# A change to a kernel

A Trainium2 kernel in raw Bass. Each change is traced through the code before it is run; then its result is given, and at the end why.

## The inputs

From the reference program:

~~~python
D_MODEL = 1024
BATCH = 1
SEQ = 512
DEPTH = 1
HEAD_DIM = 64
SB_WIDTH = D_MODEL // 2
N_HEADS_SB = SB_WIDTH // HEAD_DIM
DSA_WIDTH = D_MODEL // 2
N_HEADS_DSA = DSA_WIDTH // HEAD_DIM
KV_DIM = HEAD_DIM
IDX_HEADS = 8
IDX_DIM = 64
INDEX_TOPK_MAX = 256
BLOCK_Q = 128
REL_BUCKETS = 32
REL_MAX_DIST = 128
N_EXPERTS = 16
N_GROUPS = 4
EXPERTS_PER_GROUP = N_EXPERTS // N_GROUPS
TOP_K = 2
D_EXPERT = D_MODEL // 2
N_MOD = 6
EPS = 1e-6
IN_SIZES = [SB_WIDTH, SB_WIDTH, SB_WIDTH,
            DSA_WIDTH, KV_DIM, KV_DIM,
            IDX_HEADS * IDX_DIM, IDX_DIM, IDX_HEADS,
            D_MODEL, D_MODEL]
N_IN = int(sum(IN_SIZES))
IN_OFFSETS = [int(o) for o in np.cumsum(IN_SIZES)[:-1]]
kernel_name = "hybrid_stickbreak_dsa_grouped_moe_adaln"
_drawn_inputs = setup_inputs
def setup_inputs(seed: int = 0) -> dict:
    key = jax.random.key(seed)
    ks = jax.random.split(key, 20)
    f32 = jnp.float32
    nrm = lambda k, shape, s: jax.random.normal(k, shape, f32) * s
    return {
        "x": nrm(ks[0], (BATCH, SEQ, D_MODEL), 1.0),
        "c": nrm(ks[1], (BATCH, D_MODEL), 1.0),
        "w_ada": nrm(ks[2], (DEPTH, D_MODEL, N_MOD * D_MODEL), 0.5 * D_MODEL ** -0.5),
        "b_ada": nrm(ks[3], (DEPTH, N_MOD * D_MODEL), 0.02),
        "norm1_g": 1.0 + nrm(ks[4], (DEPTH, D_MODEL), 0.02),
        "w_in": nrm(ks[5], (DEPTH, D_MODEL, N_IN), D_MODEL ** -0.5),
        "q_norm_g": 1.0 + nrm(ks[6], (DEPTH, HEAD_DIM), 0.02),
        "k_norm_g": 1.0 + nrm(ks[7], (DEPTH, KV_DIM), 0.02),
        "rel_bias": nrm(ks[8], (REL_BUCKETS, N_HEADS_DSA), 0.5),
        "w_o_a": nrm(ks[9], (DEPTH, SB_WIDTH, D_MODEL), SB_WIDTH ** -0.5),
        "w_o_b": nrm(ks[10], (DEPTH, DSA_WIDTH, D_MODEL), DSA_WIDTH ** -0.5),
        "w_out": nrm(ks[11], (DEPTH, D_MODEL, D_MODEL), D_MODEL ** -0.5),
        "norm2_g": 1.0 + nrm(ks[12], (DEPTH, D_MODEL), 0.02),
        "router_w": nrm(ks[13], (D_MODEL, N_EXPERTS), D_MODEL ** -0.5),
        "router_b": nrm(ks[14], (N_EXPERTS,), 0.01),
        "w_gate": nrm(ks[15], (DEPTH, N_EXPERTS, D_MODEL, D_EXPERT), D_MODEL ** -0.5),
        "w_up": nrm(ks[16], (DEPTH, N_EXPERTS, D_MODEL, D_EXPERT), D_MODEL ** -0.5),
        "w_down": nrm(ks[17], (DEPTH, N_EXPERTS, D_EXPERT, D_MODEL), D_EXPERT ** -0.5),
    }
def setup_inputs(seed=0):
    import zlib
    import numpy as np
    out = dict(_drawn_inputs(seed))
    spreads = {}
    factors = {'norm1_g': 5.329,
     'q_norm_g': 8.0,
     'k_norm_g': 8.0,
     'rel_bias': 3.441,
     'norm2_g': 3.106,
     'router_b': 3.045}
    for name, (base, spread) in spreads.items():
        noise = np.random.default_rng([zlib.crc32(name.encode()), seed]).standard_normal(out[name].shape)
        drawn = base * np.exp(spread * noise) if base else spread * noise
        out[name] = __import__('jax').numpy.asarray(drawn.astype(out[name].dtype))
    for name, factor in factors.items():
        out[name] = (out[name] * factor).astype(out[name].dtype)
    return out
~~~

## The kernel

This version passes the check below. Parts that the changes do not touch are left out, as marked.

~~~python
from contextlib import ExitStack
import numpy as np
import concourse.bass as bass
from concourse import mybir
F32 = mybir.dt.float32
F32R = mybir.dt.float32r
BF16 = mybir.dt.bfloat16
I32 = mybir.dt.int32
ALU = mybir.AluOpType
ACT = mybir.ActivationFunctionType
AX = mybir.AxisListType
P = 128
D = 1024
S = 512
KD = D // P
NT = S // P
# ... lines 17 to 20 left out
N_EXP = 16
GROUPS = 4
EPG = N_EXP // GROUPS
# ... lines 24 to 32 left out
PASSES = S // P
# ... lines 34 to 39 left out
C_GB = C_GA + D
RAW = 4
# ... lines 42 to 48 stand in the diff
    exact = BUCKETS // 2
    f = np.maximum(dist, 1).astype(np.float32)
# ... lines 51 to 54 left out
def hybrid_layer(nc, x, c, w_ada, b_ada, norm1_g, w_in, q_norm_g, k_norm_g, rel_bias, w_o_a, w_o_b,
# ... lines 56 to 60 left out
    def at(name, shape, dt, kb):
        assert BASE + kb * 1024 + int(np.prod(shape[1:])) * (2 if dt == BF16 else 4) <= 229368
        return nc.alloc_sbuf_tensor_at(name, [P] + shape, dt, offset=BASE + int(kb * 1024))
    raw = [at(f"raw{i}", [CH], F32, 8 * i) for i in range(RAW)]
    w_hi = [at(f"w_hi{i}", [CH], F32R, 32 + 16 * i) for i in range(SPL)]
    w_lo = [at(f"w_lo{i}", [CH], F32R, 40 + 16 * i) for i in range(SPL)]
# ... lines 67 to 70 left out
    xres = at("xres", [NT, D], F32, 112)
# ... lines 72 to 113 left out
    g2row = at("g2row", [D], F32, 152)
    h2T = at("h2T", [KD, S], F32, 182)
    NG = NT * GROUPS
    r_gt = at("r_gt", [NG, EPG, EPG], F32, 132)
    r_ge = at("r_ge", [NG, EPG, EPG], F32, 133)
    r_top = at("r_top", [NG, EPG], F32, 134)
    r_pr = at("r_pr", [NG, EPG], F32, 134.5)
# ... lines 121 to 143 stand in the diff
        n = int(np.prod(shape)) * (2 if dt == BF16 else 4)
        small[0] = kb + (n + 31) // 32 * 32 / 1024
        return at(name, shape, dt, kb)
    ident = tiny("ident", [P])
    ones = tiny("ones", [P])
    negones = tiny("negones", [P])
    negtri = tiny("negtri", [P])
    before = tiny("before", [P])
# ... lines 152 to 154 left out
    iota = tiny("iota", [P])
# ... lines 156 to 158 left out
    rw = tiny("rw", [KD, N_EXP])
    rb = tiny("rb", [N_EXP])
    epsc = tiny("epsc", [1])
    wi = tiny("wi", [NT, HEADS])
    st = tiny("st", [NT, 10])
    m8 = [tiny(f"m8_{i}", [8]) for i in range(2)]
    nmax = tiny("nmax", [4])
# ... lines 166 to 171 stand in the diff
            return ctx.enter_context(nc.semaphore(name))
        wk = w_in[0].rearrange("(c k p) n -> c p k n", k=4, p=P)
        def cols(buf, n0, n1, nk=4):
            return buf[:, :].rearrange("p (k n) -> p k n", k=nk)[:, :, n0:n1]
        chunks = []
        def add_w(name, pieces, nk=4):
            chunks.append((name, nk, pieces))
# ... lines 179 to 211 left out
        N_RAW = len(chunks)
# ... lines 213 to 220 left out
        N_W = len(w_of)
        slot_count, fill = [0] * RAW, []
# ... lines 223 to 225 left out
        raw_in = [sem(f"raw_in{i}") for i in range(RAW)]
        chunk_split = sem("chunk_split")
        hi_ready = sem("hi_ready")
        w_used = sem("w_used")
        ld_x, ld_c, ld_rows, ld_small, ld_rel = (sem(n) for n in ("ld_x", "ld_c", "ld_rows", "ld_small", "ld_rel"))
        ld_toepA, ld_toepB, ld_x2, ld_g1, ld_r2, ld_g2 = (
# ... lines 232 to 234 left out
        st_bias, st_mod, st_out = sem("st_bias"), sem("st_mod"), sem("st_out")
        const_ready = sem("const_ready")
# ... lines 237 to 241 left out
        seg_ready = sem("seg_ready")
# ... lines 243 to 245 left out
        z_ps, z_soft, sp_ready, s_ps, a_ready = (
            sem(n) for n in ("z_ps", "z_soft", "sp_ready", "s_ps", "a_ready"))
        oa_ps, oa_hi, oa_sp = sem("oa_ps"), sem("oa_hi"), sem("oa_sp")
        side_ps, side_sb = sem("side_ps"), sem("side_sb")
        score_ok, score_cut = sem("score_ok"), sem("score_cut")
        mask_ready = sem("mask_ready")
        l_ps, l_sb, p_exp, p_norm, pT_ps, pT_sb = (
            sem(n) for n in ("l_ps", "l_sb", "p_exp", "p_norm", "pT_ps", "pT_sb"))
        ob_ps, ob_hi, ob_sp = sem("ob_ps"), sem("ob_hi"), sem("ob_sp")
        merged_ok, m_hi, m_sp = sem("merged_ok"), sem("m_hi"), sem("m_sp")
        x1_ready, h2_ss, h2_sd, h2_rows, h2_hiR, h2_sp = (
            sem(n) for n in ("x1_ready", "h2_ss", "h2_sd", "h2_rows", "h2_hi_ready", "h2_split"))
        h2T_ps, h2T_sb, r_ps, r_exp, r_sel, pos_ps, route_ok = (
            sem(n) for n in ("h2T_ps", "h2T_sb", "router_ps", "router_exp", "route_sel", "pos_ps", "route_ok"))
        r_lg = sem("router_logits")
# ... lines 261 to 271 stand in the diff
            SEGS += [(f"ga{half}", 0, True), (f"oa{half}", 1, True), (f"gb{half}", 0, True), (f"ob{half}", 1, True)]
        SEGS += [("wo0", 0, False), ("wo1", 1, False)]
        seg_at = {name: n for n, (name, _, _) in enumerate(SEGS)}
        def seg_done(name, m):
            return 4 * seg_at[name] + m + 1
# ... lines 277 to 281 left out
        used, n_used = [], 0
# ... lines 283 to 289 left out
        N_USED = n_used
        STEPS = [(h, i) for h in range(HEADS) for i in range(NT - 1, -1, -1)]
        OFF = [sum(S - P * j for j in range(i)) for i in range(NT)]
# ... lines 293 to 302 left out
        def _(sp):
            sp.dma_start(c_col[:, :], c[0].rearrange("(k p) -> p k", p=P),
                         allow_slow_non_contiguous=True).then_inc(ld_c, 16)
            def load(n):
                if n >= RAW:
                    sp.wait_ge(chunk_split, n - RAW + 1)
                name, nk, pieces = chunks[n]
                for a, b, src in pieces:
                    sp.dma_start(cols(raw[n % RAW], a, b, nk), src).then_inc(raw_in[n % RAW], 16)
            for n in range(3):
                load(n)
            sp.dma_start(xres[:, :, :], x[0].rearrange("(t p) d -> p t d", p=P)).then_inc(ld_x, 16)
# ... lines 315 to 347 stand in the diff
            def link(ins):
                n_chain[0] += 1
                ins.then_inc(pool_chain, 1)
                pool.wait_ge(pool_chain, n_chain[0])
            def tri(t, fill, op, base, cm, step):
                link(pool.affine_select(out=t[:, :], in_=t[:, :], compare_op=op, fill=fill, base=base,
                                        pattern=[[step, P]], channel_multiplier=cm))
            link(pool.memset(acc[:, :], 0.0))
            pool.dma_start(acc[0:1, :], b_ada[:, 0:2 * D]).then_inc(ld_bada, 16)
# ... lines 357 to 371 left out
            tri(neg_ge, 0.0, ALU.is_ge, 0, 1, -1)
            link(pool.memset(neg_gt[:, :], BIG_NEG))
# ... lines 374 to 379 stand in the diff
            pool.dma_start(rw[:, :, :], router_w.rearrange("(k p) e -> p k e", p=P)).then_inc(ld_small, 16)
# ... lines 381 to 384 left out
            pool.dma_start(toep_r[:, :, :], bass.AP(tensor=bias_d.tensor, offset=0,
# ... lines 386 to 388 left out
            for part in (1, 2):
                pool.wait_ge(seg_ready, seg_done(f"ada{part - 1}", 3))
                link(pool.memset(acc[:, :], 0.0))
                pool.dma_start(acc[0:1, :], b_ada[:, part * 2 * D:(part + 1) * 2 * D]).then_inc(ld_bada, 16)
# ... lines 393 to 397 left out
            for i in range(1, NT):
                pool.wait_ge(score_ok, HEADS * i)
                cut = score[(i - 1) % 2][:, P * i:P * i + P]
                pool.affine_select(out=cut, in_=cut, compare_op=ALU.is_ge, fill=FUTURE, base=0,
                                   pattern=[[-1, P]], channel_multiplier=1).then_inc(score_cut, 1)
# ... lines 403 to 410 left out
            pool.dma_start(xres[:, :, :], x[0].rearrange("(t p) d -> p t d", p=P)).then_inc(ld_x2, 16)
            pool.dma_start(gate1[:, :], mod_d[0][:, 0:D].partition_broadcast(P).rearrange("p a d -> p (a d)")).then_inc(ld_g1, 16)
# ... lines 413 to 420 stand in the diff
                pe.wait_ge(chunk_split, n + 1)
            def three(o, a, b, start, stop):
                pe.matmul(o, a[0], b[1], start=start, stop=False)
                pe.matmul(o, a[1], b[0], start=False, stop=False)
                return pe.matmul(o, a[0], b[0], start=False, stop=stop)
            def wpart(w, k, n0, n1):
                s_ = w % SPL
                return (w_hi[s_][:, 512 * k + n0:512 * k + n1], w_lo[s_][:, 512 * k + n0:512 * k + n1])
            def seg(name, X):
# ... lines 430 to 433 left out
                for ci, n in enumerate(raws):
                    split_ready(n)
                    for m in range(4):
                        for k in range(4):
                            kk = 4 * ci + k
# ... lines 439 to 577 left out
            def turn(u):
# ... lines 579 to 650 left out
            def gather(X, units):
                for u in units:
                    if u == 0:
                        pe.wait_ge(sel_ready, X + 2)
                    if not isinstance(X, int) or X > 0 or u >= 2:
                        pe.wait_ge(hg_sp, 2 * X + u - 1)
                    for kk in (2 * u, 2 * u + 1):
                        for tt in range(NT):
                            for n, part in enumerate((h2_hi, h2_lo)):
                                last = pe.matmul(ps[2 + u % 2][:, 2 * P * (kk % 2):2 * P * (kk % 2) + 2 * P],
# ... lines 661 to 766 stand in the diff
        def _(act):
            n_chain = [0]
            def link(ins):
                n_chain[0] += 1
                ins.then_inc(act_chain, 1)
                act.wait_ge(act_chain, n_chain[0])
            def high(n):
                w = w_of[n]
                act.wait_ge(raw_in[n % RAW], fill[n])
                if w >= SPL:
                    kind, value = used[w - SPL]
                    act.wait_ge(seg_ready if kind == "seg" else w_used, value)
                nk = 4
# ... lines 780 to 963 left out
            def rows_high(tt):
                act.wait_ge(h2_rows, tt + 1)
                if tt == 2:
                    act.wait_ge(seg_ready, seg_done("wo1", 3))
                act.activation(h2_hi[:, tt, :], h2f[tt][:, :], ACT.Copy).then_inc(h2_hiR, 1)
            def rows_turned(tt):
                for g in range(2):
                    n = 2 * tt + g
                    act.wait_ge(h2T_ps, n + 1)
                    act.activation(h2T[:, 4 * g:4 * g + 4, P * tt:P * tt + P],
                                   ps[n % 4][:, :].rearrange("p (k s) -> p k s", k=4), ACT.Copy).then_inc(h2T_sb, 1)
            mean_square(0)
            mean_square(1)
            for tt in range(NT):
                rows_high(tt)
                if tt + 2 < NT:
                    mean_square(tt + 2)
# ... lines 981 to 1076 stand in the diff
            with act.If(more > 0):
                with act.Fori(1, PASSES) as p:
                    expert_pass(p * N_EXP)
                act.nop()
        @block.vector
        def _(dve):
            n_chain = [0]
            def link(ins):
                n_chain[0] += 1
                ins.then_inc(dve_chain, 1)
                dve.wait_ge(dve_chain, n_chain[0])
# ... lines 1088 to 1162 left out
            def softplus(n):
                h, i = STEPS[n]
                w = S - P * i
                s_ = spb[h % 2][:, OFF[i]:OFF[i] + w]
# ... lines 1167 to 1314 left out
                norm2(tt)
            for tt in range(NT):
# ... lines 1317 to 1329 stand in the diff
                                   rb[:, :].unsqueeze(1).broadcast_to([P, NT, N_EXP]), ALU.add))
            dve.tensor_reduce(nmax[:, 0:NT], lg, AX.X, ALU.max, negate=True).then_inc(r_lg, 1)
            dve.wait_ge(r_exp, NT)
            link(dve.reciprocal(rsum[:, 0:NT], rsum[:, 0:NT]))
            link(dve.tensor_tensor(lg, lg, rsum[:, 0:NT].unsqueeze(2).broadcast_to([P, NT, N_EXP]), ALU.mult))
            pr = comb[:, :, :].rearrange("p t (g e) -> p (t g) e", g=GROUPS)
# ... lines 1336 to 1351 left out
            bestb = best.unsqueeze(2).broadcast_to([P, NG, EPG])
            dve.tensor_tensor(pr, r_top[:, :, :], bestb, ALU.mult).then_inc(r_sel, 1)
            link(dve.tensor_tensor(r_pr[:, :, :], r_pr[:, :, :], bestb, ALU.mult))
# ... lines 1355 to 1468 stand in the diff
    import concourse.bacc as bacc
# ... lines 1470 to 1473 left out
    args = [nc.dram_tensor(n, a.shape, mybir.dt.from_np(a.dtype), kind="ExternalInput").ap() for n, a in arrays.items()]
# ... lines 1475 to 1478 left out
~~~

## The check

Each version is built for the chip and then run in the instruction-level simulator with its race detector on. The run must end, and the outputs must be finite and agree with the reference within bounds. A version can fail by a data race, a semaphore race, a deadlock, NaN or inf, wrong values, a read of memory that it has not written, or a refusal by the build. The simulator fills memory that was never written with NaN and refuses most reads of bytes that still belong to an earlier tile.

## Change 1, to the kernel above

~~~diff
--- before.py
+++ after.py
@@ -42,7 +42,7 @@
 SPL = 3
 CH = 2048
 EC = 6
-E_RAW = 3
+E_RAW = 6
 E_SPL = 4
 def bucket_onehot():
     dist = np.maximum(S - 1 - np.arange(BIAS_LEN), 0)
@@ -121,23 +121,21 @@
     r_gs = at("r_gs", [NT, GROUPS], F32, 135)
     r_best = at("r_best", [NT, GROUPS], F32, 135.25)
     r_tot = at("r_tot", [NT], F32, 135.5)
-    yacc = at("yacc", [NT, D], F32, 128)
     hgT_hi = at("hgT_hi", [2, KD, P], F32R, 144)
     hgT_lo = at("hgT_lo", [2, KD, P], F32R, 152)
-    ye_hi = [at("ye_hi0", [D], F32R, 160), at("ye_hi1", [D], F32R, 186)]
-    ye_lo = [at("ye_lo0", [D], F32R, 164), at("ye_lo1", [D], F32R, 190)]
+    ys = [at(f"ys{i}", [D], F32, 160 + 4 * i) for i in range(2)]
     sel = at("sel", [NT, 2, P], F32R, 168)
     silu = at("silu", [F_EXP], F32, 172)
-    selT = [at(f"selT{i}", [NT, P], F32R, 174 + 2 * i) for i in range(2)]
     hid = at("hid", [F_EXP], F32, 178)
     hidT_hi = at("hidT_hi", [4, P], F32R, 180)
     hidT_lo = at("hidT_lo", [4, P], F32R, 182)
-    gate2 = at("gate2", [D], F32, 186)
+    gate2 = at("gate2", [D], F32, 174)
     posm = at("posm", [NT, N_EXP], F32, 184)
     comb = at("comb", [NT, N_EXP], F32, 184.5)
-    slot_w = at("slot_w", [2], F32, 185)
-    e_hi = w_hi + [at("w_hi3", [CH], F32R, 24)]
-    e_lo = w_lo + [at("w_lo3", [CH], F32R, 194)]
+    slot_t = at("slot_t", [NT, N_EXP, 4], F32R, 185)
+    e_raw = raw + [at("raw4", [CH], F32, 136), at("raw5", [CH], F32, 186)]
+    e_hi = w_hi + [at("w_hi3", [CH], F32R, 112)]
+    e_lo = w_lo + [at("w_lo3", [CH], F32R, 120)]
     small = [202.0]
     def tiny(name, shape, dt=F32):
         kb = small[0]
@@ -166,6 +164,10 @@
     rsum = tiny("rsum", [4])
     over_f = tiny("over_f", [1])
     over = tiny("over", [1], I32)
+    tid = tiny("tid", [NT])
+    counts = tiny("counts", [N_EXP])
+    slot_w = tiny("slot_w", [2])
+    slot_tok = tiny("slot_tok", [2], I32)
     with ExitStack() as ctx:
         ps = [ctx.enter_context(nc.psum_tensor(f"ps{i}", [P, 512], F32)) for i in range(8)]
         def sem(name):
@@ -261,11 +263,10 @@
         sel_ready, hg_ps, hg_hi, hg_sp, g_ps, u_ps, silu_ok, hid_ok, hidT_ps, hidT_h, hidT_sp = (
             sem(n) for n in ("sel_ready", "hg_ps", "hg_hi", "hg_split", "gate_ps", "up_ps", "silu_ok", "hid_ok",
                              "hidT_ps", "hidT_hi", "hidT_split"))
-        y_ps, y_hi, y_sp, selT_ps, selT_sb, sc_ps, yadd = (
-            sem(n) for n in ("y_ps", "y_hi", "y_split", "selT_ps", "selT_sb", "scatter_ps", "yadd"))
-        posm_ok = sem("posm_ok")
-        ws_ps, ws_sb, moe_over = sem("slot_weight_ps"), sem("slot_weight_sb"), sem("moe_over")
-        out_sb = sem("out_sb")
+        st_x1, idx_ok, y_sb, scat = sem("st_x1"), sem("slot_index"), sem("y_scaled"), sem("scattered")
+        tab_ok, ws_ps, posm_ok = sem("slot_table"), sem("slot_ps"), sem("posm_ok")
+        e_in = [sem(f"expert_in{i}") for i in range(E_RAW)]
+        e_top, e_split, e_used = sem("expert_hi"), sem("expert_split"), sem("expert_used")
         SEGS = [("ada0", 0, None), ("qa", 0, True), ("ka", 1, True), ("va", 0, False), ("qi", 1, True),
                 ("ada1", 0, None), ("misc", 1, None), ("qb", 0, False), ("ada2", 1, None)]
         for half in range(2):
@@ -315,33 +316,46 @@
             sp.dma_start(g1row[:, :], norm1_g.partition_broadcast(P).rearrange("p a d -> p (a d)")).then_inc(ld_rows, 16)
             for n in range(3, N_RAW):
                 load(n)
-            def expert_loads(q6, e, b):
-                gv = w_gate[0].rearrange("e (c k p) f -> e c p k f", k=4, p=P)
-                uv = w_up[0].rearrange("e (c k p) f -> e c p k f", k=4, p=P)
-                dv = w_down[0].rearrange("e (c k p) d -> e c p k d", k=2, p=P)
-                for cc in range(EC):
-                    r = (EC * b + cc) % E_RAW
-                    sp.wait_ge(chunk_split, q6 + (EC * b + cc) - E_RAW + 1 + N_RAW)
-                    src, nk = ((gv, 4), (uv, 4), (dv, 2))[cc // 2]
-                    sp.dma_start(raw[r][:, :].rearrange("p (k n) -> p k n", k=nk),
-                                 src[bass.ds(e, 1), cc % 2].rearrange("a p k n -> (a p) k n")
-                                 ).then_inc(raw_in[r], 16)
-            with sp.Fori(0, N_EXP // 2) as q:
-                for b in range(2):
-                    expert_loads(q * (2 * EC), q * 2 + b, b)
+            gv = w_gate[0].rearrange("e (c k p) f -> e c p k f", k=4, p=P)
+            uv = w_up[0].rearrange("e (c k p) f -> e c p k f", k=4, p=P)
+            dv = w_down[0].rearrange("e (c k p) d -> e c p k d", k=2, p=P)
+            def load_e(z, r, src, nk, e, h):
+                sp.dma_start(e_raw[r][:, :].rearrange("p (k n) -> p k n", k=nk),
+                             src[bass.ds(e, 1), h].rearrange("a p k n -> (a p) k n")).then_inc(e_in[r], 16)
+            def stage_loads(X, e, z0, first_):
+                for cc in range(4 if first_ else 6):
+                    r = (z0 + cc) % E_RAW
+                    z = EC * X + cc - (0 if first_ else 2)
+                    if not first_ or not isinstance(X, int):
+                        sp.wait_ge(e_split, z - E_RAW + 1) if not isinstance(z, int) or z >= E_RAW else None
+                    if isinstance(z, int) and z < E_RAW:
+                        if z < RAW:
+                            sp.wait_ge(chunk_split, N_RAW - RAW + 1 + z)
+                        elif z == RAW:
+                            sp.wait_ge(seg_ready, seg_done("oa1", 3))
+                        else:
+                            sp.wait_ge(r_ps, NT)
+                    if cc < 4:
+                        load_e(z, r, (gv, uv)[cc // 2], 4, e, cc % 2)
+                    else:
+                        load_e(z, r, dv, 2, e - 1, cc % 2)
+            def pass_loads(X0):
+                stage_loads(X0, 0, 0, True)
+                stage_loads(X0 + 1, 1, 4, False)
+                with sp.Fori(1, N_EXP // 2) as q:
+                    stage_loads(X0 + q * 2, q * 2, 4, False)
+                    stage_loads(X0 + q * 2 + 1, q * 2 + 1, 4, False)
+                for h in range(2):
+                    z = EC * (X0 + N_EXP) - 2 + h
+                    sp.wait_ge(e_split, z - E_RAW + 1)
+                    load_e(z, (4 + h) % E_RAW, dv, 2, N_EXP - 1, h)
+            pass_loads(0)
             sp.wait_ge(route_ok, 1)
             more = sp.value_load(over[0:1, 0:1], min_val=0, max_val=1)
             with sp.If(more > 0):
                 with sp.Fori(1, PASSES) as p:
-                    with sp.Fori(0, N_EXP // 2) as q:
-                        for b in range(2):
-                            expert_loads(p * (N_EXP * EC) + q * (2 * EC), q * 2 + b, b)
+                    pass_loads(p * N_EXP)
                 sp.nop()
-            ov = out[0].rearrange("(t p) d -> p t d", p=P)
-            for tt in range(NT):
-                sp.wait_ge(out_sb, tt + 1)
-                sp.dma_start(ov[:, tt], xres[:, tt]).then_inc(st_out, 16)
-            sp.wait_ge(st_out, 16 * NT)
         @block.gpsimd
         def _(pool):
             n_chain = [0]
@@ -374,6 +388,8 @@
             tri(neg_gt, 0.0, ALU.is_gt, 0, -1, 1)
             link(pool.memset(epsc[:, :], EPS))
             pool.iota(iota[:, :], pattern=[[1, P]], base=0, channel_multiplier=0,
+                      allow_small_or_imprecise_dtypes=True).then_inc(const_ready, 1)
+            pool.iota(tid[:, :], pattern=[[P, NT]], base=0, channel_multiplier=1,
                       allow_small_or_imprecise_dtypes=True).then_inc(const_ready, 1)
             pool.dma_start(qkg[:, 0:DH], q_norm_g.partition_broadcast(P).rearrange("p a d -> p (a d)")).then_inc(ld_small, 16)
             pool.dma_start(qkg[:, DH:2 * DH], k_norm_g.partition_broadcast(P).rearrange("p a d -> p (a d)")).then_inc(ld_small, 16)
@@ -413,8 +429,29 @@
             pool.wait_ge(seg_ready, seg_done("ob1", 3))
             for dst, src in ((shift2, mod_d[0][:, D:2 * D]), (amp2, mod_d[1][:, 0:D]), (g2row, norm2_g)):
                 pool.dma_start(dst[:, :], src.partition_broadcast(P).rearrange("p a d -> p (a d)")).then_inc(ld_r2, 16)
-            pool.wait_ge(moe_over, 1)
+            ov = out[0].rearrange("(t p) d -> p t d", p=P)
+            for tt in range(NT):
+                pool.wait_ge(x1_ready, NT + tt + 1)
+                pool.dma_start(ov[:, tt], xres[:, tt]).then_inc(st_x1, 16)
+            pool.wait_ge(h2_sp, NT)
+            pool.wait_ge(h2T_ps, 2 * NT)
             pool.dma_start(gate2[:, :], mod_d[1][:, D:2 * D].partition_broadcast(P).rearrange("p a d -> p (a d)")).then_inc(ld_g2, 16)
+            pool.wait_ge(st_x1, 16 * NT)
+            def scatter(X):
+                pool.wait_ge(y_sb, 2 * X + 2)
+                if X:
+                    pool.wait_ge(scat, 16 * X)
+                pool.indirect_dma_start(out[0], bass.IndirectOffsetOnAxis(slot_tok[:, X % 2:X % 2 + 1], 0),
+                                        ys[X % 2][:, :], None, compute_op=ALU.add).then_inc(scat, 16)
+            for X in range(N_EXP):
+                scatter(X)
+            pool.wait_ge(route_ok, 1)
+            more = pool.value_load(over[0:1, 0:1], min_val=0, max_val=1)
+            with pool.If(more > 0):
+                for X in range(N_EXP, PASSES * N_EXP):
+                    scatter(X)
+                pool.wait_ge(scat, 16 * PASSES * N_EXP)
+            pool.wait_ge(scat, 16 * N_EXP)
         @block.tensor
         def _(pe):
             def split_ready(n):
@@ -661,106 +698,82 @@
                                                  part[:, tt, P * kk:P * kk + P], sel[:, tt, :, :],
                                                  start=(tt == 0 and n == 0), stop=(tt == NT - 1 and n == 1))
                     last.then_inc(hg_ps, 1)
-            def turn_sel(X, b):
-                if b == 0:
-                    pe.wait_ge(ws_sb, X + 2)
+            def slot_table(X, e):
+                if not isinstance(X, int) or X > 0:
+                    pe.wait_ge(idx_ok, X)
                 else:
-                    pe.wait_ge(selT_sb, X)
-                for tt in range(NT):
-                    last = pe.transpose(ps[7][:, P * tt:P * tt + P], sel[:, tt, b, :].bitcast(F32), ident[:, :])
-                last.then_inc(selT_ps, 1)
-            def slot_weights(X, e):
-                if not isinstance(X, int) or X >= 2:
-                    pe.wait_ge(selT_sb, X)
+                    pe.wait_ge(tab_ok, 1)
                 for b in range(2):
                     for tt in range(NT):
-                        last = pe.matmul(ps[7][:, b:b + 1], sel[:, tt, b, :].bitcast(F32),
-                                         comb[:, tt, bass.ds(e + b, 1)], start=(tt == 0), stop=(tt == NT - 1))
+                        last = pe.matmul(ps[7][:, 4 * b:4 * b + 4], sel[:, tt, b, :],
+                                         slot_t[:, tt, bass.ds(e + b, 1), :].rearrange("p a n -> p (a n)"),
+                                         start=(tt == 0), stop=(tt == NT - 1))
                 last.then_inc(ws_ps, 2)
-            def scatter(X, ks):
-                for k in ks:
-                    tt, n = k // 2, k % 2
-                    if k == 0:
-                        pe.wait_ge(selT_sb, X + 2)
-                        pe.wait_ge(y_sp, 2 * X + 4)
-                    if k >= 2:
-                        pe.wait_ge(yadd, 4 * X + k - 1)
-                    o = ps[5 + k % 2][:, :]
-                    for b in range(2):
-                        pe.matmul(o, selT[b][:, tt, :], ye_lo[b][:, 512 * n:512 * n + 512], start=(b == 0), stop=False)
-                        last = pe.matmul(o, selT[b][:, tt, :], ye_hi[b][:, 512 * n:512 * n + 512], start=False,
-                                         stop=(b == 1))
-                    last.then_inc(sc_ps, 1)
-            def expert(X, e, b, first_, last_):
-                fresh = isinstance(X, int) and X == 0
-                for cc in range(4):
-                    pe.wait_ge(chunk_split, EC * X + cc + 1 + N_RAW)
-                    s_ = (EC * b + cc) % E_SPL
-                    if cc == 0:
-                        pe.wait_ge(hg_sp, 2 * (X - b) + 4)
-                        if not fresh:
-                            pe.wait_ge(silu_ok, X)
-                    if cc == 2 and not fresh:
-                        pe.wait_ge(hid_ok, X)
-                    for k in range(4):
-                        kk = 4 * (cc % 2) + k
-                        m = three(ps[cc // 2][:, :], (hgT_hi[:, b, kk, :], hgT_lo[:, b, kk, :]),
-                                  (e_hi[s_][:, 512 * k:512 * k + 512], e_lo[s_][:, 512 * k:512 * k + 512]),
-                                  kk == 0, kk == KD - 1)
-                    m.then_inc((w_used, g_ps, w_used, u_ps)[cc], 1)
-                    if not first_ and b == 0 and cc > 0:
-                        scatter(X - 2, (2 * cc - 2, 2 * cc - 1))
-                if b == 0:
-                    if not first_:
-                        scatter(X - 2, (6, 7))
-                elif not last_:
-                    gather(X + 1, (0, 1))
+            def up_chunk(X, cc, b, z0, z):
+                pe.wait_ge(e_split, z + 1)
+                s_ = (z0 + cc) % E_SPL
+                for k in range(4):
+                    kk = 4 * (cc % 2) + k
+                    m = three(ps[cc // 2][:, :], (hgT_hi[:, b, kk, :], hgT_lo[:, b, kk, :]),
+                              (e_hi[s_][:, 512 * k:512 * k + 512], e_lo[s_][:, 512 * k:512 * k + 512]),
+                              kk == 0, kk == KD - 1)
+                m.then_inc(e_used, 1)
+            def down(X, z0, z):
+                pe.wait_ge(hidT_sp, X + 1)
+                if not isinstance(X, int) or X > 0:
+                    pe.wait_ge(y_sb, 2 * X)
+                for h in range(2):
+                    pe.wait_ge(e_split, z + h + 1)
+                    s_ = (z0 + h) % E_SPL
+                    for n in range(2):
+                        for k in range(2):
+                            f = 2 * h + k
+                            a = D * k + 512 * n
+                            m = three(ps[5 + n][:, :], (hidT_hi[:, f, :], hidT_lo[:, f, :]),
+                                      (e_hi[s_][:, a:a + 512], e_lo[s_][:, a:a + 512]), f == 0, f == 3)
+                    m.then_inc(e_used, 1)
+            def turn_hid(X):
                 pe.wait_ge(hid_ok, X + 1)
-                if not fresh:
-                    pe.wait_ge(hidT_sp, X)
                 for f in range(4):
                     t = pe.transpose(ps[4][:, P * f:P * f + P], hid[:, P * f:P * f + P], ident[:, :])
                 t.then_inc(hidT_ps, 1)
+            def stage(X, e, b, first_, last_):
+                z0 = 0 if first_ else 10 - 6 * b
+                z = EC * X - (0 if first_ else 2)
+                fresh = isinstance(X, int) and X == 0
                 if b == 0:
-                    turn_sel(X, 0)
-                    turn_sel(X + 1, 1)
-                elif not last_:
-                    slot_weights(X + 1, e + 1)
-                    gather(X + 1, (2, 3))
-                pe.wait_ge(hidT_sp, X + 1)
-                if b == 1:
-                    pe.wait_ge(y_sp, 2 * X)
-                elif not fresh:
-                    pe.wait_ge(yadd, 4 * X)
-                for cc in range(4, 6):
-                    pe.wait_ge(chunk_split, EC * X + cc + 1 + N_RAW)
-                    s_ = (EC * b + cc) % E_SPL
-                    for n in range(2):
-                        for k in range(2):
-                            f = 2 * (cc - 4) + k
-                            a = D * k + 512 * n
-                            m = three(ps[5 + n][:, :], (hidT_hi[:, f, :], hidT_lo[:, f, :]),
-                                      (e_hi[s_][:, a:a + 512], e_lo[s_][:, a:a + 512]), f == 0, f == 3)
-                    m.then_inc((w_used, y_ps)[cc - 4], 1)
+                    pe.wait_ge(hg_sp, 2 * X + 4)
+                if not fresh:
+                    pe.wait_ge(silu_ok, X)
+                up_chunk(X, 0, b, z0, z)
+                up_chunk(X, 1, b, z0, z + 1)
+                if not fresh:
+                    pe.wait_ge(hid_ok, X)
+                up_chunk(X, 2, b, z0, z + 2)
+                up_chunk(X, 3, b, z0, z + 3)
+                if b == 1 and not last_:
+                    gather(X + 1, range(4))
+                if not first_:
+                    down(X - 1, z0 + 4, z + 4)
+                turn_hid(X)
+                if b == 0:
+                    slot_table(X, e)
             def expert_pass(X0):
-                gather(X0, (0, 1))
-                slot_weights(X0, 0)
-                gather(X0, (2, 3))
-                expert(X0, 0, 0, True, False)
-                expert(X0 + 1, 1, 1, False, False)
+                gather(X0, range(4))
+                stage(X0, 0, 0, True, False)
+                stage(X0 + 1, 1, 1, False, False)
                 with pe.Fori(1, N_EXP // 2 - 1) as q:
-                    expert(X0 + q * 2, q * 2, 0, False, False)
-                    expert(X0 + q * 2 + 1, q * 2 + 1, 1, False, False)
-                expert(X0 + N_EXP - 2, N_EXP - 2, 0, False, False)
-                expert(X0 + N_EXP - 1, N_EXP - 1, 1, False, True)
-                scatter(X0 + N_EXP - 2, range(8))
+                    stage(X0 + q * 2, q * 2, 0, False, False)
+                    stage(X0 + q * 2 + 1, q * 2 + 1, 1, False, False)
+                stage(X0 + N_EXP - 2, N_EXP - 2, 0, False, False)
+                stage(X0 + N_EXP - 1, N_EXP - 1, 1, False, True)
+                down(X0 + N_EXP - 1, 10, EC * (X0 + N_EXP) - 2)
             pe.wait_ge(h2_sp, NT)
             expert_pass(0)
             pe.wait_ge(route_ok, 1)
             more = pe.value_load(over[0:1, 0:1], min_val=0, max_val=1)
             with pe.If(more > 0):
                 with pe.Fori(1, PASSES) as p:
-                    pe.wait_ge(yadd, p * (4 * N_EXP))
                     expert_pass(p * N_EXP)
                 pe.nop()
         @block.scalar
@@ -981,96 +994,64 @@
                 if tt:
                     rows_turned(tt - 1)
             rows_turned(NT - 1)
-            def high_e(X, cc, b):
-                z_ = EC * b + cc
-                s_ = z_ % E_SPL
-                act.wait_ge(raw_in[z_ % E_RAW], slot_count[z_ % E_RAW] + 32 * (X - b) + 16 * (z_ // E_RAW + 1))
-                if cc >= 4:
-                    act.wait_ge(*((w_used, N_USED + 3 * X + 1), (g_ps, X + 1))[cc - 4])
-                elif not isinstance(X, int) or X >= 1:
-                    act.wait_ge(*((w_used, N_USED + 3 * X - 1), (u_ps, X), (w_used, N_USED + 3 * X), (y_ps, X))[cc])
-                elif cc < SPL:
-                    kind, value = used[max(w for w in range(N_W) if w % SPL == cc)]
+            def high_e(z, zi, turn):
+                r, s_ = zi % E_RAW, zi % E_SPL
+                act.wait_ge(e_in[r], 16 * turn)
+                if not isinstance(z, int) or z >= E_SPL:
+                    act.wait_ge(e_used, z - E_SPL + 1)
+                elif z < SPL:
+                    kind, value = used[max(w for w in range(N_W) if w % SPL == z)]
                     act.wait_ge(seg_ready if kind == "seg" else w_used, value)
                 else:
-                    act.wait_ge(chunk_split, N_RAW)
-                act.activation(e_hi[s_][:, :], raw[z_ % E_RAW][:, :], ACT.Copy).then_inc(hi_ready, 1)
+                    act.wait_ge(h2_rows, NT)
+                    act.wait_ge(st_x1, 16 * NT)
+                act.activation(e_hi[s_][:, :], e_raw[r][:, :], ACT.Copy).then_inc(e_top, 1)
             for cc in range(3):
-                high_e(0, cc, 0)
+                high_e(cc, cc, 1)
             for tt in range(NT):
                 act.wait_ge(r_lg, 1)
                 act.activation(comb[:, tt, :], comb[:, tt, :], ACT.Exp, bias=nmax[:, tt:tt + 1],
                                accum_out=rsum[:, tt:tt + 1]).then_inc(r_exp, 1)
-            def y_high(X, b):
-                act.wait_ge(y_ps, X + 1)
-                if not isinstance(X, int) or X >= 2:
-                    act.wait_ge(sc_ps, 4 * (X - b))
-                for n in range(2):
-                    act.activation(ye_hi[b][:, 512 * n:512 * n + 512], ps[5 + n][:, :], ACT.Copy).then_inc(y_hi, 1)
             def hg_high(X, u):
                 act.wait_ge(hg_ps, 2 * X + u + 1)
                 act.activation(hgT_hi[:, :, 2 * u:2 * u + 2, :].rearrange("p b k s -> p k b s"),
                                ps[2 + u % 2][:, :].rearrange("p (k b s) -> p k b s", k=2, b=2), ACT.Copy).then_inc(hg_hi, 1)
-            def selT_copy(X, b):
-                act.wait_ge(selT_ps, X + 1)
-                if not isinstance(X, int) or X >= 2:
-                    act.wait_ge(sc_ps, 4 * (X - b))
-                act.activation(selT[b][:, :, :], ps[7][:, :].rearrange("p (t s) -> p t s", t=NT), ACT.Copy
-                               ).then_inc(selT_sb, 1)
-            def weight_copy(X):
-                act.wait_ge(ws_ps, X + 2)
-                if not isinstance(X, int) or X >= 2:
-                    act.wait_ge(hid_ok, X)
-                act.activation(slot_w[:, :], ps[7][:, 0:2], ACT.Copy).then_inc(ws_sb, 2)
-            def expert(X, b, first_, last_):
+            def stage(X, b, first_, last_):
+                z = EC * X - (0 if first_ else 2)
+                z0 = 0 if first_ else 10 - 6 * b
+                nz, nz0 = EC * X + 4, 4 + 6 * b
+                high_e(z + 3, z0 + 3, X + 1)
                 if not first_:
-                    y_high(X - 1, 1 - b)
-                high_e(X, 3, b)
-                high_e(X, 4, b)
-                act.wait_ge(g_ps, X + 1)
+                    high_e(z + 4, z0 + 4, X + 1)
+                act.wait_ge(e_used, z + 2)
                 if not isinstance(X, int) or X >= 1:
                     act.wait_ge(hid_ok, X)
                 act.activation(silu[:, :], ps[0][:, :], ACT.Silu).then_inc(silu_ok, 1)
-                high_e(X, 5, b)
-                if not last_:
-                    high_e(X + 1, 0, 1 - b)
+                if not first_:
+                    high_e(z + 5, z0 + 5, X + 1)
+                high_e(nz, nz0, X + 1)
                 if b == 1 and not last_:
-                    hg_high(X + 1, 0)
-                    hg_high(X + 1, 1)
+                    for u in range(4):
+                        hg_high(X + 1, u)
+                high_e(nz + 1, nz0 + 1, X + 1)
                 act.wait_ge(hidT_ps, X + 1)
-                if not isinstance(X, int) or X >= 1:
-                    act.wait_ge(y_ps, X)
                 act.activation(hidT_hi[:, :, :], ps[4][:, :].rearrange("p (k s) -> p k s", k=4), ACT.Copy
                                ).then_inc(hidT_h, 1)
-                if b == 0:
-                    selT_copy(X, 0)
-                    selT_copy(X + 1, 1)
-                elif not last_:
-                    weight_copy(X + 1)
-                    hg_high(X + 1, 2)
                 if not last_:
-                    high_e(X + 1, 1, 1 - b)
-                if b == 1 and not last_:
-                    hg_high(X + 1, 3)
-                if not last_:
-                    high_e(X + 1, 2, 1 - b)
+                    high_e(nz + 2, nz0 + 2, X + 2)
             def expert_pass(X0):
                 if not isinstance(X0, int):
                     for cc in range(3):
-                        high_e(X0, cc, 0)
-                hg_high(X0, 0)
-                hg_high(X0, 1)
-                weight_copy(X0)
-                hg_high(X0, 2)
-                hg_high(X0, 3)
-                expert(X0, 0, True, False)
-                expert(X0 + 1, 1, False, False)
+                        high_e(EC * X0 + cc, cc, X0 + 1)
+                for u in range(4):
+                    hg_high(X0, u)
+                stage(X0, 0, True, False)
+                stage(X0 + 1, 1, False, False)
                 with act.Fori(1, N_EXP // 2 - 1) as q:
-                    expert(X0 + q * 2, 0, False, False)
-                    expert(X0 + q * 2 + 1, 1, False, False)
-                expert(X0 + N_EXP - 2, 0, False, False)
-                expert(X0 + N_EXP - 1, 1, False, True)
-                y_high(X0 + N_EXP - 1, 1)
+                    stage(X0 + q * 2, 0, False, False)
+                    stage(X0 + q * 2 + 1, 1, False, False)
+                stage(X0 + N_EXP - 2, 0, False, False)
+                stage(X0 + N_EXP - 1, 1, False, True)
             expert_pass(0)
             act.wait_ge(route_ok, 1)
             more = act.value_load(over[0:1, 0:1], min_val=0, max_val=1)
@@ -1317,13 +1298,12 @@
                 dve.wait_ge(h2_hiR, tt + 1)
                 dve.tensor_tensor(h2_lo[:, tt, :], h2f[tt][:, :], h2_hi[:, tt, :].bitcast(F32), ALU.subtract
                                   ).then_inc(h2_sp, 1)
-            def low_e(X, cc, b):
-                z_ = EC * b + cc
-                s_ = z_ % E_SPL
-                dve.wait_ge(hi_ready, N_W + EC * X + cc + 1)
-                dve.tensor_tensor(e_lo[s_][:, :], raw[z_ % E_RAW][:, :], e_hi[s_][:, :].bitcast(F32), ALU.subtract
-                                  ).then_inc(chunk_split, 1)
-            low_e(0, 0, 0)
+            def low_e(z, zi):
+                r, s_ = zi % E_RAW, zi % E_SPL
+                dve.wait_ge(e_top, z + 1)
+                dve.tensor_tensor(e_lo[s_][:, :], e_raw[r][:, :], e_hi[s_][:, :].bitcast(F32), ALU.subtract
+                                  ).then_inc(e_split, 1)
+            low_e(0, 0)
             dve.wait_ge(r_ps, NT)
             lg = comb[:, :, :]
             link(dve.tensor_tensor(lg, ps[4][:, 0:NT * N_EXP].rearrange("p (t e) -> p t e", t=NT),
@@ -1355,114 +1335,115 @@
             link(dve.tensor_reduce(r_tot[:, :], r_pr[:, :, :].rearrange("p (t g) e -> p t (g e)", t=NT), AX.X, ALU.add))
             link(dve.reciprocal(r_tot[:, :], r_tot[:, :]))
             for cc in (1, 2):
-                low_e(0, cc, 0)
+                low_e(cc, cc)
             dve.wait_ge(pos_ps, 1)
-            link(dve.scalar_tensor_tensor(out=posm[:, :, :].rearrange("p t e -> p (t e)"), in0=ps[5][:, 0:NT * N_EXP],
-                                          scalar=1.0, in1=comb[:, :, :].rearrange("p t e -> p (t e)"),
-                                          op0=ALU.add, op1=ALU.mult))
-            link(dve.tensor_scalar(posm[:, :, :], posm[:, :, :], -1.0, None, ALU.add))
+            dve.tensor_copy(counts[:, :], ps[6][:, 0:N_EXP])
+            link(dve.tensor_tensor(posm[:, :, :], tid[:, :].unsqueeze(2).broadcast_to([P, NT, N_EXP]),
+                                   ps[5][:, 0:NT * N_EXP].rearrange("p (t e) -> p t e", t=NT), ALU.subtract))
+            dve.tensor_reduce(over_f[:, :], counts[:, :], AX.X, ALU.max)
+            link(dve.tensor_tensor(posm[:, :, :], posm[:, :, :], counts[:, :].unsqueeze(1).broadcast_to([P, NT, N_EXP]),
+                                   ALU.add))
+            rank = r_gt[:, :, :, :].rearrange("p a b c -> p (a b c)")[:, 0:NT * N_EXP].rearrange("p (t e) -> p t e", t=NT)
+            link(dve.tensor_tensor(rank, ps[5][:, 0:NT * N_EXP].rearrange("p (t e) -> p t e", t=NT), posm[:, :, :],
+                                   ALU.subtract))
+            link(dve.tensor_tensor(rank, rank, comb[:, :, :], ALU.mult))
+            link(dve.tensor_tensor(posm[:, :, :], posm[:, :, :], rank, ALU.add))
             link(dve.tensor_tensor(comb[:, :, :], r_pr[:, :, :].rearrange("p (t g) e -> p t (g e)", t=NT),
                                    r_tot[:, :].unsqueeze(2).broadcast_to([P, NT, N_EXP]), ALU.mult))
-            link(dve.tensor_reduce(over_f[:, :], ps[6][:, 0:N_EXP], AX.X, ALU.max))
             dve.tensor_scalar(over[:, :], over_f[:, :], P + 0.5, None, ALU.is_gt).then_inc(route_ok, 1)
+            def slot_rows():
+                dve.tensor_copy(slot_t[:, :, :, 0], tid[:, :].unsqueeze(2).broadcast_to([P, NT, N_EXP]))
+                link(dve.tensor_copy(slot_t[:, :, :, 1], comb[:, :, :]))
+                dve.tensor_tensor(slot_t[:, :, :, 2], comb[:, :, :], slot_t[:, :, :, 1].bitcast(F32), ALU.subtract
+                                  ).then_inc(tab_ok, 1)
             def pick(X, e):
                 if not isinstance(X, int) or X >= 2:
-                    dve.wait_ge(selT_ps, X)
+                    dve.wait_ge(hg_ps, 2 * X)
+                    dve.wait_ge(ws_ps, X)
                 for b in range(2):
                     dve.tensor_tensor(sel[:, :, b, :], iota[:, :].unsqueeze(1).broadcast_to([P, NT, P]),
                                       posm[:, :, bass.ds(e + b, 1)].broadcast_to([P, NT, P]), ALU.is_equal
                                       ).then_inc(sel_ready, 1)
-            def y_low(X, b):
+            def slot_index(X, b):
+                dve.wait_ge(ws_ps, X - b + 2)
+                if not isinstance(X, int) or X >= 2:
+                    dve.wait_ge(scat, 16 * (X - 1))
+                dve.tensor_copy(slot_tok[:, b:b + 1], ps[7][:, 4 * b:4 * b + 1])
+                dve.tensor_reduce(slot_w[:, b:b + 1], ps[7][:, 4 * b + 1:4 * b + 3], AX.X, ALU.add).then_inc(idx_ok, 1)
+            def scaled(X, b, last_=False):
+                dve.wait_ge(e_used, EC * X + (6 if last_ else 10))
+                if not isinstance(X, int) or X >= 2:
+                    dve.wait_ge(scat, 16 * (X - 1))
+                dve.wait_ge(idx_ok, X + 1)
                 for n in range(2):
-                    dve.wait_ge(y_hi, 2 * X + n + 1)
-                    dve.tensor_tensor(ye_lo[b][:, 512 * n:512 * n + 512], ps[5 + n][:, :],
-                                      ye_hi[b][:, 512 * n:512 * n + 512].bitcast(F32), ALU.subtract).then_inc(y_sp, 1)
+                    dve.scalar_tensor_tensor(out=ys[b][:, 512 * n:512 * n + 512], in0=ps[5 + n][:, :],
+                                             scalar=slot_w[:, b:b + 1], in1=gate2[:, 512 * n:512 * n + 512],
+                                             op0=ALU.mult, op1=ALU.mult).then_inc(y_sb, 1)
             def hg_low(X, u):
                 dve.wait_ge(hg_hi, 2 * X + u + 1)
                 part = lambda t: t[:, :, 2 * u:2 * u + 2, :].rearrange("p b k s -> p k b s")
                 dve.tensor_tensor(part(hgT_lo), ps[2 + u % 2][:, :].rearrange("p (k b s) -> p k b s", k=2, b=2),
                                   part(hgT_hi).bitcast(F32), ALU.subtract).then_inc(hg_sp, 1)
-            def adds(X, ks):
-                for k in ks:
-                    tt, n = k // 2, k % 2
-                    dve.wait_ge(sc_ps, 4 * X + k + 1)
-                    ya = yacc[:, tt, 512 * n:512 * n + 512]
-                    dve.tensor_tensor(ya, ps[5 + k % 2][:, :], ya, ALU.add).then_inc(yadd, 1)
-            def expert(X, e, b, first_, last_):
-                if not first_:
-                    y_low(X - 1, 1 - b)
+            def stage(X, e, b, first_, second_, last_):
+                z = EC * X - (0 if first_ else 2)
+                z0 = 0 if first_ else 10 - 6 * b
+                nz, nz0 = EC * X + 4, 4 + 6 * b
+                if not first_ and not second_:
+                    scaled(X - 2, b)
+                low_e(z + 3, z0 + 3)
                 if b == 1 and not last_:
                     pick(X + 1, e + 1)
-                spread = not first_ and b == 0
-                low_e(X, 3, b)
-                if spread:
-                    adds(X - 2, (0, 1))
-                low_e(X, 4, b)
-                if spread:
-                    adds(X - 2, (2, 3))
-                low_e(X, 5, b)
-                if spread:
-                    adds(X - 2, (4, 5))
+                if not first_:
+                    low_e(z + 4, z0 + 4)
+                    low_e(z + 5, z0 + 5)
+                low_e(nz, nz0)
                 dve.wait_ge(silu_ok, X + 1)
-                dve.wait_ge(u_ps, X + 1)
-                dve.wait_ge(ws_sb, X - b + 2)
+                dve.wait_ge(e_used, z + 4)
                 if not isinstance(X, int) or X >= 1:
                     dve.wait_ge(hidT_ps, X)
-                dve.scalar_tensor_tensor(out=hid[:, :], in0=silu[:, :], scalar=slot_w[:, b:b + 1], in1=ps[1][:, :],
-                                         op0=ALU.mult, op1=ALU.mult).then_inc(hid_ok, 1)
-                if spread:
-                    adds(X - 2, (6, 7))
+                dve.tensor_tensor(hid[:, :], ps[1][:, :], silu[:, :], ALU.mult).then_inc(hid_ok, 1)
                 if b == 1 and not last_:
-                    hg_low(X + 1, 0)
-                    hg_low(X + 1, 1)
+                    for u in range(4):
+                        hg_low(X + 1, u)
+                low_e(nz + 1, nz0 + 1)
                 dve.wait_ge(hidT_h, X + 1)
                 dve.tensor_tensor(hidT_lo[:, :, :], ps[4][:, :].rearrange("p (k s) -> p k s", k=4),
                                   hidT_hi[:, :, :].bitcast(F32), ALU.subtract).then_inc(hidT_sp, 1)
                 if not last_:
-                    low_e(X + 1, 0, 1 - b)
-                if b == 1 and not last_:
-                    hg_low(X + 1, 2)
-                if not last_:
-                    low_e(X + 1, 1, 1 - b)
-                if b == 1 and not last_:
-                    hg_low(X + 1, 3)
-                if not last_:
-                    low_e(X + 1, 2, 1 - b)
+                    low_e(nz + 2, nz0 + 2)
+                slot_index(X, b)
             def expert_pass(X0):
                 pick(X0, 0)
                 if not isinstance(X0, int):
                     for cc in range(3):
-                        low_e(X0, cc, 0)
+                        low_e(EC * X0 + cc, cc)
                 for u in range(4):
                     hg_low(X0, u)
                 if isinstance(X0, int):
-                    link(dve.memset(yacc[:, :, :], 0.0))
-                expert(X0, 0, 0, True, False)
-                expert(X0 + 1, 1, 1, False, False)
-                with dve.Fori(1, N_EXP // 2 - 1) as q:
-                    expert(X0 + q * 2, q * 2, 0, False, False)
-                    expert(X0 + q * 2 + 1, q * 2 + 1, 1, False, False)
-                expert(X0 + N_EXP - 2, N_EXP - 2, 0, False, False)
-                expert(X0 + N_EXP - 1, N_EXP - 1, 1, False, True)
-                y_low(X0 + N_EXP - 1, 1)
-                adds(X0 + N_EXP - 2, range(8))
+                    slot_rows()
+                    dve.wait_ge(ld_g2, 16)
+                stage(X0, 0, 0, True, False, False)
+                stage(X0 + 1, 1, 1, False, True, False)
+                stage(X0 + 2, 2, 0, False, False, False)
+                stage(X0 + 3, 3, 1, False, False, False)
+                with dve.Fori(2, N_EXP // 2 - 1) as q:
+                    stage(X0 + q * 2, q * 2, 0, False, False, False)
+                    stage(X0 + q * 2 + 1, q * 2 + 1, 1, False, False, False)
+                stage(X0 + N_EXP - 2, N_EXP - 2, 0, False, False, False)
+                stage(X0 + N_EXP - 1, N_EXP - 1, 1, False, False, True)
+                scaled(X0 + N_EXP - 2, 0)
+                scaled(X0 + N_EXP - 1, 1, True)
+            dve.memset(slot_t[:, :, :, :].bitcast(F32), 0.0)
             expert_pass(0)
-            dve.wait_ge(yadd, 4 * N_EXP)
             more = dve.value_load(over[0:1, 0:1], min_val=0, max_val=1)
             with dve.If(more > 0):
                 with dve.Fori(1, PASSES) as p:
-                    dve.wait_ge(selT_ps, p * N_EXP)
+                    dve.wait_ge(hg_ps, p * (2 * N_EXP))
+                    dve.wait_ge(ws_ps, p * N_EXP)
                     dve.tensor_scalar(posm[:, :, :], posm[:, :, :], float(-P), None, ALU.add).then_inc(posm_ok, 1)
                     dve.wait_ge(posm_ok, p)
                     expert_pass(p * N_EXP)
-                    dve.wait_ge(yadd, (p + 1) * (4 * N_EXP))
                 dve.nop()
-            link(dve.memset(over_f[:, :], 0.0))
-            dve.memset(over_f[:, :], 0.0).then_inc(moe_over, 1)
-            dve.wait_ge(ld_g2, 16)
-            for tt in range(NT):
-                link(dve.tensor_tensor(yacc[:, tt, :], yacc[:, tt, :], gate2[:, :], ALU.mult))
-                dve.tensor_tensor(xres[:, tt, :], xres[:, tt, :], yacc[:, tt, :], ALU.add).then_inc(out_sb, 1)
 _INS = ["x", "c", "w_ada", "b_ada", "norm1_g", "w_in", "q_norm_g", "k_norm_g", "rel_bias", "w_o_a", "w_o_b", "w_out",
         "norm2_g", "router_w", "router_b", "w_gate", "w_up", "w_down"]
 def kernel(**inputs):
~~~

### Trace

1. Hunks in order.
- `E_RAW` 3→6.
- SBUF: yacc, ye and selT go; `ys` 160–168, gate2 174–178, `slot_t` 185–186, raw4 136–144, raw5 186–194, w_hi3 112–120, w_lo3 120–128.
- Four tiny tiles.
- Semaphores `st_x1, idx_ok, y_sb, scat, tab_ok, e_in, e_top, e_split, e_used`.
- SP: new chunk order, no output store.
- Pool: `tid`, store of xres, gate2 load, scatter-adds to `out`.
- PE: `down` of X-1 runs in stage X; slot table in ps7.
- ACT and DVE: matching stages, new posm, `scaled`.

2. Sizes. `slot_t` is 4·16·4·4 = 1024 bytes, so 185–186 is exact. Each raw is 8 KiB. gate2 is 4 KiB and ends where hid begins. The tiny tiles grow by 32+64+32+32 = 160 bytes; no total can be formed, and growth is small.

3. Do loads match their slots? SP stage 0 gives z=0..3 on r=0..3. Stage 1 has z0=4: z=4..9 on r=4,5,0,1,2,3. Stage 2: z=10..15, the same slots. The tail is z=94,95 on r=4,5. A pass has 96 loads, 16 per slot. ACT expects turn z//6+1: stage 1 takes z+3=7 with turn 2, nz=10 with turn 2, nz+2=12 with turn 3. Stage 2 takes 13 with turn 3. Pass 2 starts at z=96, turn 17. All agree.

4. Is raw reuse ordered? Load z waits `e_split` ≥ z-5, so chunk z-6 has been subtracted, and its ACT read came before. For z<4 the wait is `N_RAW - RAW + 1 + z`, covering chunks through N_RAW-4+z. N_RAW is in left-out lines, so slot alignment cannot be counted. z=5 waits `r_ps` NT, hence h2T at 182–198 has been read. z=4 waits `oa1`; the earlier residents of 136–144 are not printed.

5. Split slots. `high_e` waits `e_used` ≥ z-3, freeing z-4. PE order is 0..3, then 4..7 and down 8,9, then 10..13 and 14,15: one increment per chunk, ascending. z0 is 10 for b=0 and 4 for b=1; modulo 4, z=10 and z=4 give the same slots, and 12 chunks per pair preserve that. `down(15)` takes z=94, z0=10: 94%4 = 10%4 = 2.

6. Does stage 1 cycle? ACT high 7 needs e_used 4, done in stage 0. High 8 needs 5, from the first up chunk, whose split 5 came from stage 0's nz. Silu needs 6. High 9 needs 6 and high 10 needs 7; PE has split 7 from stage 0's nz+2 and hid_ok 1. DVE low 7, `pick(2)` (hg_ps 4, ws_ps 2, both from before stage 1), lows 8, 9, 10, then hid at e_used 8. PE gather(2) gets sel_ready 4; u=2 needs hg_sp 5, supplied by hg_low after ACT's hg_high. Then down(0), splits 9 and 10 present, turn_hid(1), ACT hidT_hi, high 12 at e_used 9. No cycle.

7. The y path. `down(X)` waits y_sb 2X, so ps5 and ps6 of X-1 are read. DVE runs scaled(X-1) at the start of stage X+1, the stage in which PE runs down(X). Its wait is 6X+10: down(0) ends at 10, down(14) at 94; the last uses 96. scaled(2) waits scat 16, so scatter 0 has left ys[0]. slot_index(2) also waits scat 16, which protects slot_tok[0]; scaled(0) came earlier, so it does not block itself.

8. Can scatters lose adds? The Trainium skill's DMA page says a duplicated index within one accumulate loses addends, and overlapping accumulates need a semaphore wait. Pool waits scat 16X before scatter X, and st_x1 64 before the first. For duplicates, posm = tid - ps5 + counts for unselected tokens; rank·mask changes selected ones to ps5. With ps5 the exclusive count, as the old `+1 … -1` formula implies, this is a permutation of 0..511. Each group of 128 slots names 128 distinct rows; unselected rows carry weight 0. Subtracting 128 per further pass covers the rest.

9. Slot table values. Column 0 holds at most 511, exact after one-hot selection; columns 1 and 2 are comb's high part and remainder, summed by the reduce. Column 3 is zeroed by the memset. PE waits tab_ok at X=0, later idx_ok X, so ps7 reads are over. The two start groups in ps7 run one after the other, so the second clear harms nothing. The DVE's int32 copy receives whole numbers.

10. Is xres overwritten early? e_hi[3] waits h2_rows NT and st_x1 64, so both the norm reads and the four stores are over; the DVE low part follows e_top. The h2T_ps and h2_sp waits precede the gate2 DMA; residents of 174–178 are not printed, but the h2f readers are covered.

11. Is `tid` ordered for DVE? The const_ready waiters are left out and unchanged, so they may pass on iota alone. Pool later links a memset of acc, waits pool_chain, and signals score_cut and the ld_bada DMAs, long before routing. DVE also reaches routing after PE segments following those loads. The added increment comes after iota on the same engine, so an old threshold is not met sooner.

12. Same-engine DVE reads. counts is written, then the linked posm operation finishes before the reduce reads it; the queue is FIFO. rank steps are linked, in 132–133, free by then. slot_w as a scalar follows `wait_ge(idx_ok, X + 1)`. The removed yadd wait before value_load of `over` is replaced by the idx_ok waits in scaled, whose increments follow the `over` write.

13. PSUM. ps0 is guarded by silu_ok X, ps1 by hid_ok X, ps2/3 by hg_sp, ps4 by hidT_sp inside down before turn_hid; at X=0 hid_ok 1 follows the logits read. hidT_hi is rewritten after hidT_ps X+1, issued behind down(X-1), and matmuls complete in order. Pool touches only SBUF and DRAM.

14. Weighing: no printed line leads to a fault. The riskiest new access is the accumulating scatter to `out`, closed by `pool.wait_ge(scat, 16 * X)`, the st_x1 wait and the permutation in posm. Residual doubt sits in raw4's unprinted neighbours and const_ready. The forecast is a pass.

Verdict before the run: it passes the check (chance of passing: 79 in 100).

### Result

The version passed the check. It also gave the right result on a Trainium2 chip.

## Why change 1 passed

A near version failed with a data race:

~~~text
RaceCondition: Single-core race (core 0)
WRITE(w_hi0_53) without proper synchronization with prior op READ(w_hi0_53) which is DVE instruction #548, but this WRITE is only synchronized with DVE instructions through #542.
Prior Instruction I-7828 : DVE TensorTensor wait:S[expert_hi]>=9 out=[dt.float32r@w_lo0_56_set:[[2048, 128], [1, 2048]]] in=[dt.float32@raw2_51_set:[[2048, 128], [1, 2048]], dt.float32@w_hi0_53_set:[[2048, 128], [1, 2048]]] op=AluOpType.subtract  update:S[expert_split]++1
[cut]
~~~

From that version to this one (the hunks that bear on the fault; 2 others are left out):

~~~diff
--- before.py
+++ after.py
@@ -739,5 +739,5 @@
                 t.then_inc(hidT_ps, 1)
             def stage(X, e, b, first_, last_):
-                z0 = 0 if first_ else 4
+                z0 = 0 if first_ else 10 - 6 * b
                 z = EC * X - (0 if first_ else 2)
                 fresh = isinstance(X, int) and X == 0
@@ -768,5 +768,5 @@
                 stage(X0 + N_EXP - 2, N_EXP - 2, 0, False, False)
                 stage(X0 + N_EXP - 1, N_EXP - 1, 1, False, True)
-                down(X0 + N_EXP - 1, 4, EC * (X0 + N_EXP) - 2)
+                down(X0 + N_EXP - 1, 10, EC * (X0 + N_EXP) - 2)
             pe.wait_ge(h2_sp, NT)
             expert_pass(0)
@@ -997,5 +997,5 @@
             def high_e(z, zi, turn):
                 r, s_ = zi % E_RAW, zi % E_SPL
-                act.wait_ge(e_in[r], 16 * turn + 16 * (zi // E_RAW))
+                act.wait_ge(e_in[r], 16 * turn)
                 if not isinstance(z, int) or z >= E_SPL:
                     act.wait_ge(e_used, z - E_SPL + 1)
@@ -1019,9 +1019,9 @@
             def stage(X, b, first_, last_):
                 z = EC * X - (0 if first_ else 2)
-                z0 = 0 if first_ else 4
-                nz, nz0 = EC * X + 4, 4
-                high_e(z + 3, z0 + 3, X + (1 if first_ else 0))
+                z0 = 0 if first_ else 10 - 6 * b
+                nz, nz0 = EC * X + 4, 4 + 6 * b
+                high_e(z + 3, z0 + 3, X + 1)
                 if not first_:
-                    high_e(z + 4, z0 + 4, X + (1 if first_ else 0))
+                    high_e(z + 4, z0 + 4, X + 1)
                 act.wait_ge(e_used, z + 2)
                 if not isinstance(X, int) or X >= 1:
@@ -1029,5 +1029,5 @@
                 act.activation(silu[:, :], ps[0][:, :], ACT.Silu).then_inc(silu_ok, 1)
                 if not first_:
-                    high_e(z + 5, z0 + 5, X + (1 if first_ else 0))
+                    high_e(z + 5, z0 + 5, X + 1)
                 high_e(nz, nz0, X + 1)
                 if b == 1 and not last_:
@@ -1039,5 +1039,5 @@
                                ).then_inc(hidT_h, 1)
                 if not last_:
-                    high_e(nz + 2, nz0 + 2, X + 1)
+                    high_e(nz + 2, nz0 + 2, X + 2)
             def expert_pass(X0):
                 if not isinstance(X0, int):
@@ -1387,6 +1387,6 @@
             def stage(X, e, b, first_, second_, last_):
                 z = EC * X - (0 if first_ else 2)
-                z0 = 0 if first_ else 4
-                nz, nz0 = EC * X + 4, 4
+                z0 = 0 if first_ else 10 - 6 * b
+                nz, nz0 = EC * X + 4, 4 + 6 * b
                 if not first_ and not second_:
                     scaled(X - 2, b)
~~~

The easiest thing to break was the choice of split slot. `high_e` reuses a slot on `act.wait_ge(e_used, z - E_SPL + 1)`, which frees chunk z-4 only, so the slot index must equal z modulo 4. `z0 = 0 if first_ else 10 - 6 * b` and `nz0 = EC * X + 4, 4 + 6 * b` keep that: chunk 10 gets index 10, slot 2, where the awaited chunk 6 lived. Twelve chunks per pair preserve it through the loop.

The near version used 4 for both parities. Stage 1's `high_e(nz, nz0, X + 1)` then put chunk 10 in slot 0, still waiting only for e_used 7. The message names the reader: `S[expert_hi]>=9`, `raw2`, `w_lo0`, `w_hi0` is `low_e` of chunk 8. e_used 7 implies the split of chunk 6, not that of chunk 8. The message as printed does not name the writing instruction; by the code it is chunk 10's high copy, since that is ACT's next write to slot 0 after chunk 8's, and the write after that (chunk 14) waits e_used 11, which covers the split of chunk 8.

The raw slot was right either way, since 4 and 10 agree modulo 6. The changed turn arithmetic in `high_e` gives the same values in pass one, for example 32 for chunk 10. The deciding rule, that a wait must cover the slot's last reader, comes from the code and the message.

The trace in hindsight. The forecast was right. Step 5 took up the deciding place and correctly matched `e_used` to chunk z-4, the ascending order and chunk 94. Its words "modulo 4, z=10 and z=4 give the same slots" are false: 10%4 = 2 and 4%4 = 0. They agree only modulo 6, and treating them as equal modulo 4 is the near version's fault. Step 14 ranked the scatter as riskiest and missed this index.

The other recounted values hold, among them 94 and 96 for `scaled`, turn 17 and 160 bytes. Steps 4, 10 and 11 rested on left-out lines: N_RAW's alignment, the residents of 136–144 and 174–178, and the const_ready waiters. The simulator result leaves no failure there for this build; the chip result was also right.

To carry over. When a loop body addresses two rings of different sizes with a static index, check that the index matches the running chunk count modulo each ring size in both halves of the unrolled pair, since a wait for chunk z-4 protects only that chunk's slot.
